# A change to a kernel

A Trainium2 kernel in raw Bass. Each change is traced through the code before it is run; then its result is given, and at the end why.

## The inputs

From the reference program:

~~~python
D_MODEL = 1024
BATCH = 1
SEQ = 2048
DEPTH = 2
DEC_BATCH = 8
DEC_SEQ = 4
PAST_LEN = 2048
PAGE_SIZE = 128
MIX_WIDTH = D_MODEL
RWKV_WIDTH = MIX_WIDTH // 2
RWKV_HEAD_DIM = 64
RWKV_HEADS = RWKV_WIDTH // RWKV_HEAD_DIM
DECAY_RANK = 64
ICLR_RANK = 64
DIFF_WIDTH = MIX_WIDTH - RWKV_WIDTH
DIFF_HEAD_DIM = 64
DIFF_K_DIM = 2 * DIFF_HEAD_DIM
DIFF_V_DIM = 2 * DIFF_HEAD_DIM
DIFF_HEADS = DIFF_WIDTH // DIFF_V_DIM
DIFF_QK = DIFF_HEADS * DIFF_K_DIM
SHIFT_COLS = 3 * RWKV_WIDTH + DECAY_RANK + ICLR_RANK
IN_COLS = SHIFT_COLS + RWKV_WIDTH + 2 * DIFF_QK + DIFF_WIDTH + DIFF_WIDTH
Q_BLOCK = 128
RMS_EPS = 1e-6
SUBLN_EPS = 1e-5
GN_EPS = 64e-5
kernel_name = "hymba_rwkv7_diffattn_step"
~~~

The reference program's inputs, by name, type and shape:

~~~text
x_prompt: float32 [1, 2048, 1024]
x_sample: float32 [8, 4, 1024]
cache_k: float32 [2, 160, 128, 4, 128]
cache_v: float32 [2, 160, 128, 4, 128]
page_table: int32 [8, 16]
state_rwkv: float32 [2, 8, 8, 64, 64]
state_shift: float32 [2, 8, 1664]
norm_w: float32 [2, 1024]
w_in: float32 [2, 1024, 4224]
shift_mu: float32 [2, 1664]
decay_w0: float32 [2, 512]
decay_lora_b: float32 [2, 64, 512]
iclr_a0: float32 [2, 512]
iclr_lora_b: float32 [2, 64, 512]
key_k: float32 [2, 512]
key_a: float32 [2, 512]
bonus_r_k: float32 [2, 8, 64]
lnx_w: float32 [2, 512]
lnx_b: float32 [2, 512]
lam_q1: float32 [2, 64]
lam_k1: float32 [2, 64]
lam_q2: float32 [2, 64]
lam_k2: float32 [2, 64]
subln_w: float32 [2, 128]
w_out: float32 [2, 1024, 1024]
final_norm_w: float32 [1024]
~~~

## The kernel

This version passes the check below. Parts that the changes do not touch are left out, as marked.

~~~python
import math
from contextlib import ExitStack
import concourse.bass as bass
from concourse import mybir
from concourse.alu_op_type import AluOpType as ALU
ACT = mybir.ActivationFunctionType
AX = mybir.AxisListType
F32 = mybir.dt.float32
F32R = mybir.dt.float32r
I32 = mybir.dt.int32
P = 128
ARENA = 49000
D = 1024
KT = D // P
SEQ = 2048
NS = 32
TOK = SEQ + NS
DEPTH = 2
COLS = 4224
CB = COLS // P
NT = SEQ // P
GRP = 512
RMS_EPS = 1e-6
GN_EPS = 64e-5
RW = 512
TG = 416
CH = 64
NC = GRP // CH
C_LINKS = 2 * 16 + 2 * 16 + 5
LEVELS = (2, 4, 8, 16, 32)
DECAY = math.exp(-0.5)
HEADS = 4
SUBLN_EPS = 1e-5
BLOCKS = [i // 4 + 1 for i in range(NT)]
FIRST = [sum(BLOCKS[:i]) for i in range(NT + 1)]
Q_ROW, K_ROW, V_ROW, DG_ROW = 2176, 2688, 3200, 3712
NEG = -1e30
N_PHYS = 160
GATE_ROW = 3 * RW + 2 * 64
class Mark:
    def __init__(self, sem, per, unit=1, credit=0):
        self.sem, self.per, self.unit, self.credit, self.j = sem, per, unit, credit, 0
    def inc(self, ins):
        ins.then_inc(self.sem, self.unit)
        self.j += 1
    def link(self, eng, n, ins):
        self.inc(ins)
        self.wait(eng, n, self.j)
    def wait(self, eng, n, j):
        assert 0 < j <= self.per
        eng.wait_ge(self.sem, (n * self.per + j + self.credit) * self.unit)
        if eng is Mark.pe and not isinstance(n, int):
            eng.sem_inc(Mark.tick, 1)
    def wait_before(self, eng, n):
        assert self.credit
        eng.wait_ge(self.sem, (n * self.per + self.credit) * self.unit)
    def wait_ge(self, eng, n, j):
        if isinstance(n, int) and n == 0:
            return
        eng.wait_ge(self.sem, ((n - 1) * self.per + j) * self.unit)
    def grant(self, eng):
        eng.sem_inc(self.sem, self.credit * self.unit)
    def close(self):
        assert self.j == self.per, (self.sem, self.j, self.per)
        self.j = 0
class Phases:
    def __init__(self, nc, arrive, go, tick, clear, per_layer):
        self.nc, self.arrive, self.go, self.tick, self.clear, self.per_layer = nc, arrive, go, tick, clear, per_layer
# ... lines 69 to 83 left out
def build(nc, ins, outs):
    x_in, w_in, norm_w = ins["x"], ins["w_in"], ins["norm_w"]
    xcur = nc.dram_tensor("x_cur", (TOK, D), F32, kind="Internal").ap()
    PT = outs["proj_t"]
    ctx = ExitStack()
    with ctx:
        def sb(name, shape, dt=F32):
            return ctx.enter_context(nc.sbuf_tensor(name, shape, dt))
        def ps(name, shape, dt=F32):
            return ctx.enter_context(nc.psum_tensor(name, shape, dt))
        def sem(name):
            return ctx.enter_context(nc.semaphore(name))
        psum = ps("psum", [P, 8, 512])
        shared, used = [], [0]
        def phase_sems():
            used[0] = 0
        def psem(name):
            if used[0] == len(shared):
                shared.append(sem(f"phase_sem{used[0]}"))
            used[0] += 1
            return shared[used[0] - 1]
        bank = [psum[:, i, :] for i in range(8)]
        ident = sb("ident", [P, P])
        eps_rms, eps_gn = sb("eps_rms", [P, 1]), sb("eps_gn", [P, 1])
        with nc.sbuf_tensor("h_parts", [P, 2, KT, TOK], F32R) as h_parts, nc.sbuf_tensor("w_parts", [P, 3, 2, KT, P], F32R) as w_parts:
# ... lines 109 to 111 left out
            def __init__(self):
                self.at = 0
            def __call__(self, *dims):
                n = math.prod(dims)
                v = arena[:, self.at:self.at + n]
                self.at += n
                assert self.at <= ARENA, self.at
                if len(dims) == 1:
                    return v
                names = "abcd"[:len(dims)]
                return v.rearrange("p (%s) -> p %s" % (" ".join(names), " ".join(names)), **dict(zip(names, dims)))
        cv = Carve()
        h_hi, h_lo = h_parts[:, 0], h_parts[:, 1]
        w_hi, w_lo = [[w_parts[:, u, i] for u in range(3)] for i in range(2)]
        cv.at = split_a
# ... lines 127 to 130 left out
        cv.at = resident
# ... lines 132 to 141 left out
        MT = nc.dram_tensor("mixed_t", (D, TOK), F32, kind="Internal").ap()
        cv = Carve()
# ... lines 144 to 146 left out
        SMB, SMK = cv(NC, 2, P), cv(NC, 2, P)
# ... lines 148 to 157 left out
        X, XT, Yl = cv(NC, P), cv(NC, P), cv(NC, P)
        V_tok, MV, Uv, U, WT = cv(NC, CH), cv(NC, CH), cv(NC, CH), cv(NC, CH), cv(NC, P)
        Z = cv(4, 2, CH)
# ... lines 161 to 163 left out
        r_sems = []
        def mark(name, per, unit=1, credit=0):
            m = Mark(psem("r_" + name), per, unit, credit)
            r_sems.append(m.sem)
            return m
        NL = len(LEVELS)
# ... lines 170 to 192 left out
        def units(eng, pair):
            pair(None, (0, 0, 0))
            with eng.Fori(0, 3) as tg:
                for cb in range(4):
                    pair((tg * 4 + cb, cb, tg), (tg * 4 + (cb + 1), (cb + 1) % 4, tg + (cb + 1) // 4))
            for cb in range(4):
                pair((12 + cb, cb, 3), (13 + cb, cb + 1, 3) if cb < 3 else None)
        def dyn(start, n):
            return slice(start, start + n) if isinstance(start, int) else bass.ds(start, n)
        def rwkv_sync(sp, l):
            for dst, src in ((mS, "mS"), (mR, "mR"), (mX1, "mX1"), (mL, "mL"), (ones_b, "ones_b")):
                sp.dma_start(dst, ins[src]).then_inc(r_cst, 16)
            sp.dma_start(prm[:, :, :], ins["prm"][bass.ds(l * 4, 4)].rearrange("c p k -> p c k")).then_inc(r_cst, 16)
            sp.dma_start(lwp[:, :, :, :], ins["lorap"][bass.ds(l, 1)].rearrange("l p c a k -> (l p) c a k")).then_inc(r_cst, 16)
            def pair(s_, p_):
                if p_ is None:
                    return
                n, cb, tg = p_
                if cb == 0:
                    free_lora.wait_before(sp, tg)
                    sp.dma_start(rawl[:, :], PT[bass.ds(l * COLS + 12 * P, P), dyn(tg * GRP, GRP + 1)]).then_inc(r_inl, 16)
                free_raw.wait_before(sp, n)
                for j in (1, 0, 2):
                    sp.dma_start(raw[:, j, :], PT[bass.ds(l * COLS + (j * RW + cb * P), P), dyn(tg * GRP, GRP + 1)]).then_inc(r_in, 16)
                pD.wait_ge(sp, n, sD_SG)
                sp.dma_start(gate[:, :], PT[bass.ds(l * COLS + (GATE_ROW + cb * P), P), dyn(tg * GRP + 1, GRP)]).then_inc(r_g, 16)
# ... lines 219 to 352 left out
        def rwkv_vector(dve, l):
# ... lines 354 to 365 left out
                def mixed(out, j, mu, prev):
                    pA.wait(dve, n, j)
                    return dve.scalar_tensor_tensor(out, prev, prm[:, cb, mu:mu + 1], cop[:, mu, :], ALU.mult, ALU.add)
# ... lines 369 to 424 left out
            def chain(s_, c, half):
                n, cb, tg = s_
                if half == 0:
                    uP.wait(dve, n, c + 1)
                    uD.inc(dve.tensor_tensor(U[:, c, :], bank[0][:, c * CH:(c + 1) * CH], Uv[:, c, :], ALU.add))
                else:
                    zP.wait(dve, n, c + 1)
                    if c:
                        zD.wait(dve, n, c)
                    zD.inc(dve.scalar_tensor_tensor(Z[:, cb, (c + 1) % 2, :], Z[:, cb, c % 2, :], E[:, cb % 2, c, CH:CH + 1],
                                                    bank[1][:, c * CH:(c + 1) * CH], ALU.mult, ALU.add))
# ... lines 436 to 465 left out
            def pair(s_, p_):
# ... lines 467 to 477 left out
                if p_:
# ... lines 479 to 490 left out
                    for v in range(NL):
# ... lines 492 to 496 left out
                        for g in range(2):
                            xP.wait(dve, n, 2 * v + g + 1)
                            dst = X if v < NL - 1 else XT
                            if v < NL - 1:
                                xt_ok.wait(dve, n, 2 * v + g + 1) if v == 0 else xx.wait(dve, n, 2 * v - 1 + g)
                            else:
                                xt_ok.wait(dve, n, 2 * v + g + 1)
# ... lines 504 to 554 left out
            def group(g, out, lhs, rhs, first=0):
                for c in range(4 * g, 4 * g + 4):
                    mm = pe.matmul(out[:, (c - 4 * g) * P:(c - 4 * g + 1) * P], lhs(c), rhs(c), start=True, stop=True)
                return mm
            def turn(g, out, src):
                for c in range(4 * g, 4 * g + 4):
                    mm = pe.transpose(out[:, (c - 4 * g) * P:(c - 4 * g + 1) * P], src(c), ident[:, :])
                return mm
# ... lines 563 to 574 left out
                def out_turn():
                    fD.wait(pe, s_[0], F_YN)
                    if p_:
                        bkE.wait(pe, p_[0], 1)
                    for c in range(NC):
                        mm = pe.transpose(bank[6 + c // 4][0:64, (c % 4) * P:(c % 4 + 1) * P], yc[:, c * CH:(c + 1) * CH], ident[:, :])
                    fP.inc(mm)
# ... lines 582 to 646 left out
        cv = Carve()
        phase_sems()
        kT, qz, vT, vtok = cv(SEQ), cv(2, SEQ), cv(SEQ), cv(NT, P)
        cg, csg, cmix = cv(SEQ), cv(SEQ), cv(SEQ)
        S = cv(2, 2, SEQ)
        PT_ = cv(2, NT, P)
        O, osq = cv(NT, P), cv(P)
        mxp, nm, l12, cc_, ssq, fs = cv(2, 8), cv(2, 2), cv(NT, 2), cv(4), cv(NT), cv(NT)
        lam, lamv, sub = cv(4, 64), cv(8), cv(4)
        dmask = cv(P)
        c_lv = psem("c_lv")
        c_sems = [c_lv]
        def cmark(name, per, unit=1, credit=0):
            m = Mark(psem("c_" + name), per, unit, credit)
            c_sems.append(m.sem)
            return m
        NB = FIRST[NT]
        c_in = cmark("in", 5, 16)
        c_cst, c_z, c_lam, c_sto = [cmark(n, 1) for n in ("cst", "zero", "lam", "store")]
        vt_ok, ve_ok = cmark("v_turned", 4), cmark("v_out", 4)
        s_ok, se_ok = cmark("scores", NB), cmark("scores_out", NB)
        mx_ok, ex_ok, cb_ok = cmark("max", NT), cmark("exp", NT), cmark("diff", NT)
        pt_ok, pa_ok, pd_ok = cmark("turned", NB), cmark("turned_act", NB // 2), cmark("turned_dve", NB // 2)
        pv_ok, o_ok, on_ok = cmark("pv", NT), cmark("o_out", NT), cmark("o_scaled", 1)
        rt_ok, ot_ok, oe_ok = cmark("root", 1), cmark("o_turned", 4), cmark("head", 4, credit=4)
        gt_ok, sg_ok = cmark("gate_tanh", 1), cmark("gate", 1)
        cl = cmark("dve_chain", C_LINKS)
        def attn_sync(sp, l):
            sp.dma_start(dmask[:, :], ins["dmask"]).then_inc(c_cst.sem, 16)
            sp.dma_start(lam[:, :, :], ins["lam"][bass.ds(l, 1)].rearrange("l p a b -> (l p) a b")).then_inc(c_cst.sem, 16)
            sp.dma_start(sub[:, 0:3], ins["sub"][bass.ds(l, 1)].rearrange("l p a -> (l p) a")).then_inc(c_cst.sem, 16)
            c_z.wait(sp, 0, 1)
            with sp.Fori(0, HEADS) as h:
                oe_ok.wait_before(sp, h)
                base = l * COLS + h * P
                for dst, row, n in ((kT[:, :], K_ROW, P), (qz[0:64, 0, :], Q_ROW, 64), (qz[64:128, 1, :], Q_ROW + 64, 64), (vT[:, :], V_ROW, P), (cg[:, :], DG_ROW, P)):
                    sp.dma_start(dst, PT[bass.ds(base + row, n), 1:SEQ + 1]).then_inc(c_in.sem, 16)
        def attn_scalar(act, l):
            act.wait_ge(c_lam.sem, 1)
            act.activation(lamv[:, 2:4], lamv[:, 0:2], ACT.Exp).then_inc(c_lam.sem, 1)
            with act.Fori(0, HEADS) as h:
                for g in range(4):
                    vt_ok.wait(act, h, g + 1)
                    ve_ok.inc(act.activation(vtok[:, 4 * g:4 * g + 4, :], bank[4 + g % 2].rearrange("p (c t) -> p c t", c=4), ACT.Copy))
                gt_ok.inc(act.activation(csg[:, :], cg[:, :], ACT.Tanh, scale=0.5))
                def back(i):
                    for g in range(BLOCKS[i]):
                        G = FIRST[i] + g
                        if G % 2 == 0:
                            pt_ok.wait(act, h, G + 1)
                            w = min(4, i + 1 - 4 * g)
                            pa_ok.inc(act.activation(PT_[:, i % 2, 4 * g:4 * g + w, :], bank[4][:, 0:w * P].rearrange("p (c t) -> p c t", t=P), ACT.Copy))
                    pv_ok.wait(act, h, i + 1)
                    act.activation(O[:, i, :], bank[6][:, 0:P], ACT.Copy)
                    o_ok.inc(act.activation(osq[:, :], bank[6][:, 0:P], ACT.Square, accum_out=ssq[:, i:i + 1]))
                for i in range(NT + 1):
                    if i < NT:
                        mx_ok.wait(act, h, i + 1)
                        w = (i + 1) * P
                        for a in range(2):
                            e = act.activation(S[:, i % 2, a, 0:w], S[:, i % 2, a, 0:w], ACT.Exp, bias=nm[:, i % 2, a:a + 1], accum_out=l12[:, i, a:a + 1])
                        ex_ok.inc(e)
                    if i:
                        back(i - 1)
                rt_ok_in = on_ok
                cl.wait(act, h, C_LINKS - 1)
                rt_ok.inc(act.activation(fs[:, :], fs[:, :], ACT.Sqrt))
                oe_ok.wait(act, h, 4)
                act.dma_start(MT[bass.ds(RW + h * P, P), 0:SEQ], cmix[:, :]).then_inc(c_sto.sem, 16)
                for m in (ve_ok, gt_ok, pa_ok, o_ok, ex_ok, rt_ok):
                    m.close()
            act.wait_ge(c_sto.sem, 16 * 5)
        def attn_vector(dve, l):
            oe_ok.grant(dve)
# ... lines 721 to 725 left out
            lk(dve.tensor_tensor(lam[:, 0:2, :], lam[:, 0:2, :], lam[:, 2:4, :], ALU.mult), 1)
            dve.tensor_reduce(lamv[:, 0:2], lam[:, 0:2, :], AX.X, ALU.add).then_inc(c_lam.sem, 1)
            dve.wait_ge(c_lam.sem, 2)
            lk(dve.tensor_tensor(lamv[:, 4:5], lamv[:, 3:4], lamv[:, 2:3], ALU.subtract), 2)
# ... lines 730 to 732 left out
            with dve.Fori(0, HEADS) as h:
                def back(i):
                    w = (i + 1) * P
                    ex_ok.wait(dve, h, i + 1)
                    cl.link(dve, h, dve.reciprocal(cc_[:, 0:1], l12[:, i, 1:2]))
                    cl.link(dve, h, dve.tensor_scalar(cc_[:, 1:2], cc_[:, 0:1], l12[:, i, 0:1], lamv[:, 5:6], ALU.mult, ALU.mult))
                    cb_ok.inc(dve.scalar_tensor_tensor(S[:, i % 2, 0, 0:w], S[:, i % 2, 1, 0:w], cc_[:, 1:2], S[:, i % 2, 0, 0:w], ALU.mult, ALU.add))
                    for g in range(BLOCKS[i]):
                        G = FIRST[i] + g
                        if G % 2:
                            pt_ok.wait(dve, h, G + 1)
                            q = min(4, i + 1 - 4 * g)
                            pd_ok.inc(dve.tensor_copy(PT_[:, i % 2, 4 * g:4 * g + q, :], bank[5][:, 0:q * P].rearrange("p (c t) -> p c t", t=P)))
                for i in range(NT + 1):
                    if i < NT:
                        if i > 1:
                            pt_ok.wait(dve, h, FIRST[i - 1])
                        nb, wl = BLOCKS[i], (i % 4) * P
                        for j in range(nb):
                            J = FIRST[i] + j
                            s_ok.wait(dve, h, J + 1)
                            w = GRP if j < nb - 1 else wl
                            for a in range(2):
                                ps_ = bank[2 * (J % 2) + a]
                                if w:
                                    x_ = dve.tensor_scalar(S[:, i % 2, a, j * GRP:j * GRP + w], ps_[:, 0:w], 0.125, NEG, ALU.mult, ALU.max, accum_out=mxp[:, a, j:j + 1])
                                if j == nb - 1:
                                    x_ = dve.scalar_tensor_tensor(S[:, i % 2, a, i * P:(i + 1) * P], ps_[:, w:w + P], 0.125, dmask[:, :], ALU.mult, ALU.add)
                            se_ok.inc(x_)
                        se_ok.wait(dve, h, FIRST[i + 1])
                        nm_n = nb if wl else nb - 1
                        cl.link(dve, h, dve.tensor_reduce(mxp[:, :, nm_n:nm_n + 1], S[:, i % 2, :, i * P:(i + 1) * P], AX.X, ALU.max))
                        cl.link(dve, h, dve.tensor_reduce(nm[:, i % 2, :], mxp[:, :, 0:nm_n + 1], AX.X, ALU.max))
                        mx_ok.inc(dve.tensor_scalar(nm[:, i % 2, :], nm[:, i % 2, :], -1.0, None, ALU.mult))
                    if i == 1:
                        gt_ok.wait(dve, h, 1)
                        sg_ok.inc(dve.scalar_tensor_tensor(csg[:, :], csg[:, :], 1.0, cg[:, :], ALU.add, ALU.mult))
                    if i:
                        back(i - 1)
                o_ok.wait(dve, h, NT)
                cl.link(dve, h, dve.tensor_tensor(fs[:, :], l12[:, :, 0], l12[:, :, 0], ALU.mult))
                cl.link(dve, h, dve.tensor_scalar(fs[:, :], fs[:, :], SUBLN_EPS * P, None, ALU.mult))
                cl.link(dve, h, dve.tensor_tensor(fs[:, :], fs[:, :], ssq[:, :], ALU.add))
# ... lines 776 to 778 left out
                on_ok.inc(dve.tensor_tensor(O[:, :, :], O[:, :, :], fs[:, :].unsqueeze(2).to_broadcast([P, NT, P]), ALU.mult))
                dve.wait_ge(c_sto.sem, (h + 1) * 16)
                sg_ok.wait(dve, h, 1)
# ... lines 782 to 784 left out
                for m in (se_ok, mx_ok, cb_ok, pd_ok, on_ok, sg_ok, oe_ok, cl):
                    m.close()
        def attn_tensor(pe, l):
            with pe.Fori(0, HEADS) as h:
                pe.wait_ge(c_in.sem, (h + 1) * 80)
                for g in range(4):
                    if g > 1:
                        ve_ok.wait(pe, h, g - 1)
                    for c in range(4):
                        mm = pe.transpose(bank[4 + g % 2][:, c * P:(c + 1) * P], vT[:, (4 * g + c) * P:(4 * g + c + 1) * P], ident[:, :])
                    vt_ok.inc(mm)
                def back(i):
                    if i == 0:
                        ve_ok.wait(pe, h, 4)
                    cb_ok.wait(pe, h, i + 1)
                    for g in range(BLOCKS[i]):
                        G = FIRST[i] + g
                        if G >= 2:
                            (pa_ok if G % 2 == 0 else pd_ok).wait(pe, h, G // 2)
                        for c in range(min(4, i + 1 - 4 * g)):
                            k = 4 * g + c
                            mm = pe.transpose(bank[4 + G % 2][:, c * P:(c + 1) * P], S[:, i % 2, 0, k * P:(k + 1) * P], ident[:, :])
                        pt_ok.inc(mm)
                    if i:
                        o_ok.wait(pe, h, i)
                    for g in range(BLOCKS[i]):
                        G = FIRST[i] + g
                        (pa_ok if G % 2 == 0 else pd_ok).wait(pe, h, G // 2 + 1)
                        for c in range(min(4, i + 1 - 4 * g)):
                            k = 4 * g + c
                            mm = pe.matmul(bank[6][:, 0:P], PT_[:, i % 2, k, :], vtok[:, k, :], start=(k == 0), stop=(k == i))
                    pv_ok.inc(mm)
                for i in range(NT + 1):
                    if i < NT:
                        for j in range(BLOCKS[i]):
                            J = FIRST[i] + j
                            w = min(GRP, (i + 1) * P - j * GRP)
                            if J >= 2:
                                se_ok.wait(pe, h, J - 1)
                            for a in range(2):
                                mm = pe.matmul(bank[2 * (J % 2) + a][:, 0:w], qz[:, a, i * P:(i + 1) * P], kT[:, j * GRP:j * GRP + w], start=True, stop=True)
                            s_ok.inc(mm)
                    if i:
                        back(i - 1)
                on_ok.wait(pe, h, 1)
                for g in range(4):
                    if g > 1:
                        oe_ok.wait(pe, h, g - 1)
                    for c in range(4):
                        mm = pe.transpose(bank[4 + g % 2][:, c * P:(c + 1) * P], O[:, 4 * g + c, :], ident[:, :])
                    ot_ok.inc(mm)
                for m in (vt_ok, s_ok, pt_ok, pv_ok, ot_ok):
                    m.close()
        cv = Carve()
# ... lines 839 to 846 left out
        def dslice(t, n):
            return slice(t * P, t * P + n) if isinstance(t, int) else bass.ds(t * P, n)
        def each_tile(eng, tile):
            with eng.Fori(0, NT // 2) as i:
                for u in range(2):
                    tile(i, i * 2 + u, u, P)
            tile(NT // 2, NT, 0, NS)
        def out_sync(sp, l):
            sp.dma_start(wo[:, :, :], ins["w_out"][bass.ds(l, 1)].rearrange("l p k n -> (l p) k n")).then_inc(d_cst, 16)
            sp.dma_start(fw[:, :], ins["fw"]).then_inc(d_cst, 16)
            def tile(i, t, u, n):
                sp.wait_ge(d_y, t + 1)
                sp.dma_start(mt[u][:, :, 0:n], MT[:, dslice(t, n)].rearrange("(k p) t -> p k t", p=P)).then_inc(d_mt[u], 16)
                sp.wait_ge(d_xs[u], (i + 1) * 16)
                sp.dma_start(xo[0:n, u, :], xcur[dslice(t, n), :]).then_inc(d_mt[u], 16)
            each_tile(sp, tile)
        def out_scalar(act, l):
            for s_ in d_xs + d_ys:
                act.sem_inc(s_, 16)
            def tile(i, t, u, n):
                act.wait_ge(d_res, t + 1)
                act.dma_start(xcur[dslice(t, n), :], xo[0:n, u, :]).then_inc(d_xs[u], 16)
                act.activation(osq2[0:n, :], xo[0:n, u, :], ACT.Square, accum_out=ost2[0:n, u:u + 1]).then_inc(d_ssq, 1)
                act.wait_ge(d_ssq, t + 1)
                act.activation(ost2[0:n, 2 + u:3 + u], ost2[0:n, u:u + 1], ACT.Sqrt, bias=eps_rms[0:n, :], scale=1.0 / D).then_inc(d_rt, 1)
                act.wait_ge(d_y, t + 3)
                act.dma_start(outs["y"][dslice(t, n), :], yo[0:n, u, :]).then_inc(d_ys[u], 16)
            each_tile(act, tile)
            for u in range(2):
                act.wait_ge(d_xs[u], 16 * (NT // 2 + 2 - u))
                act.wait_ge(d_ys[u], 16 * (NT // 2 + 2 - u))
        def out_vector(dve, l):
            dve.sem_inc(d_y, 2)
            dve.wait_ge(d_cst, 32)
            def tile(i, t, u, n):
                dve.wait_ge(d_mt[u], (i + 1) * 32)
                dve.wait_ge(d_mm, t + 1)
                for q in range(2):
                    r_ = dve.tensor_tensor(xo[0:n, u, q * GRP:(q + 1) * GRP], bank[2 * u + q][0:n, :], xo[0:n, u, q * GRP:(q + 1) * GRP], ALU.add)
                r_.then_inc(d_res, 1)
                dve.wait_ge(d_rt, t + 1)
                dve.reciprocal(ost2[0:n, 4 + u:5 + u], ost2[0:n, 2 + u:3 + u]).then_inc(d_rc, 1)
                dve.wait_ge(d_rc, t + 1)
                dve.wait_ge(d_ys[u], (i + 1) * 16)
                dve.scalar_tensor_tensor(yo[0:n, u, :], xo[0:n, u, :], ost2[0:n, 4 + u:5 + u], fw[0:n, :], ALU.mult, ALU.mult).then_inc(d_y, 1)
            each_tile(dve, tile)
        def out_tensor(pe, l):
            pe.wait_ge(d_cst, 32)
            pe.sem_inc(d_res, 0) if False else None
            def tile(i, t, u, n):
                pe.wait_ge(d_mt[u], (i + 1) * 32)
                pe.wait_ge(d_y, t + 1)
                for q in range(2):
                    for k in range(KT):
                        mm = pe.matmul(bank[2 * u + q][0:n, :], mt[u][:, k, 0:n], wo[:, k, q * GRP:(q + 1) * GRP], start=(k == 0), stop=(k == KT - 1))
                mm.then_inc(d_mm, 1)
            each_tile(pe, tile)
        cv = Carve()
# ... lines 905 to 922 left out
        T_IN = 16 * 17
        bcast = lambda v, n: v.unsqueeze(2).to_broadcast([P, v.shape[1], n])
        grp = lambda v: v.rearrange("p c (b t) -> p (c b) t", t=4)
        A_TW, A_ZW, A_ZA, A_NRM, A_E, A_EI, A_GT, A_AV, A_BK, A_MV, A_WT, A_UT, A_U, A_Y, A_SQ, A_RS = range(1, 17)
        P_Z, P_SS, P_BO, P_AV, P_SC, P_MAB, P_BK, P_MV, P_Y, P_XT, P_WT, P_UT, P_U, P_YD, P_ZN, P_MU, P_VAR = range(1, 18)
        def rsmp_sync(sp, l):
            lo_ = l * COLS
            for dst, src in ((t_raw[:, :, :], PT[bass.ds(lo_, 13 * P), SEQ + 1:].rearrange("(j p) t -> p j t", p=P)),
                             (t_prev[:, :, :], ins["prev"][bass.ds(l, 1)].rearrange("l p j b -> (l p) j b")),
                             (t_mu[:, :], ins["mu13"][bass.ds(l, 1)].rearrange("l p j -> (l p) j")),
                             (t_gate[:, :, :], PT[bass.ds(lo_ + GATE_ROW, RW), SEQ + 1:].rearrange("(j p) t -> p j t", p=P)),
                             (t_prm[:, :, :], ins["prm"][bass.ds(l * 4, 4)].rearrange("c p k -> p c k")),
                             (t_lw[:, :, :], ins["lora"][bass.ds(l * 4, 4)].rearrange("c p k -> p c k")),
                             (t_Z[:, :, :, :], ins["z0"][bass.ds(l, 1)].rearrange("l p c b v -> (l p) c b v")),
                             (t_mS[0:64], ins["tmS"]), (t_mR[:, :], ins["tmR"]), (t_mX[0:NS], ins["tmX"]), (t_eye[0:NS, :], ins["eye"][0:NS, 0:NS]),
                             (t_bm[0:64], ins["tbm"]), (t_ones[:, :], ins["ones_b"]), (t_mean[:, :], ins["mean_b"])):
                sp.dma_start(dst, src).then_inc(t_in, 16)
        def rsmp_scalar(act, l):
            N_IN = 16 * 14
            act.wait_ge(t_in, N_IN)
            act.wait_ge(t_d, 4)
            act.activation(t_tw[0:64, :], t_dif[0:64, 12, :], ACT.Tanh).then_inc(t_a, 1)
            act.wait_ge(t_d, 5)
            act.activation(t_zw[:, :, :], t_zw[:, :, :], ACT.Tanh, scale=0.5).then_inc(t_a, 1)
            act.wait_ge(t_d, 6)
            act.activation(t_ta[:, :, :], t_ta[:, :, :], ACT.Tanh, scale=0.5).then_inc(t_a, 1)
            act.wait_ge(t_p, P_SS)
            act.activation(t_rn[:, :, :], bank[2][:, 0:P].rearrange("p (c t) -> p c t", c=4), ACT.Sqrt).then_inc(t_a, 1)
            act.wait_ge(t_d, 8)
            act.activation(t_E[:, :, :, 1:5].rearrange("p c b t -> p (c b) t"), t_L[:, :].rearrange("p (g t) -> p g t", t=4), ACT.Exp).then_inc(t_a, 1)
            act.activation(t_Ei[:, :, :], t_L[:, :].rearrange("p (c t) -> p c t", c=4), ACT.Exp, scale=-1.0).then_inc(t_a, 1)
            act.activation(t_sg[:, :, :], t_gate[:, :, :], ACT.Tanh, scale=0.5).then_inc(t_a, 1)
            act.wait_ge(t_p, P_AV)
            act.activation(t_AVt[0:64, :, :], bank[4][0:64].rearrange("p (c t) -> p c t", c=4), ACT.Copy).then_inc(t_a, 1)
# ... lines 957 to 968 left out
            act.wait_ge(t_d, T_YC)
            act.activation(t_ys[:, :, :], t_yc[:, :, :], ACT.Square).then_inc(t_a, 1)
            act.wait_ge(t_p, P_VAR)
            act.activation(t_rs[:, :, :], bank[1][:, 0:P].rearrange("p (c t) -> p c t", c=4), ACT.Sqrt, bias=eps_gn[:, :]).then_inc(t_a, 1)
            act.wait_ge(t_d, T_ZN)
            act.dma_start(outs["ss"][bass.ds(l * RW, RW)].rearrange("(c p) b v -> p c b v", p=P), t_Zn[:, :, :, :]).then_inc(t_sto, 16)
            act.wait_ge(t_d, T_END)
            act.dma_start(MT[0:RW, SEQ:TOK].rearrange("(c p) t -> p c t", p=P), t_mix[:, :, :]).then_inc(t_sto, 16)
            act.wait_ge(t_sto, 32)
        T_YC, T_ZN, T_END = 37, 36, 46
        def rsmp_vector(dve, l):
            k = [0]
            def step(ins_, hold=True):
                k[0] += 1
                ins_.then_inc(t_d, 1)
                if hold:
                    dve.wait_ge(t_d, k[0])
                return k[0]
# ... lines 987 to 1058 left out
        def rsmp_gpsimd(pool, l):
            pool.wait_ge(t_in, 16 * 14)
            pool.memset(t_E[:, :, :, 0:1], 1.0)
            pool.wait_ge(t_d, 4)
            pool.tensor_tensor(t_kkr[:, :, :], t_dif[:, 4:8, :], bcast(t_prm[:, :, 6], NS), ALU.mult).then_inc(t_g, 1)
            pool.wait_ge(t_g, 1)
            pool.tensor_tensor(t_sq[:, :, :], t_kkr[:, :, :], t_kkr[:, :, :], ALU.mult).then_inc(t_g, 1)
            pool.wait_ge(t_d, 24)
            for a in range(2):
                g_ = pool.tensor_tensor(t_BKh[:, :, a, :].rearrange("p c (b t) -> p c b t", t=4), t_BK[:, :, a, :].rearrange("p c (b t) -> p c b t", t=4),
                                        t_E[:, :, :, 4:5].to_broadcast([P, 4, 8, 4]), ALU.mult)
            g_.then_inc(t_g, 1)
# ... lines 1071 to 1153 left out
        cv = Carve()
        phase_sems()
        PG, NP, KS = 128, SEQ // 128, 8
# ... lines 1157 to 1165 left out
        def umark(name, per, unit=1, credit=0):
            m = Mark(psem("u_" + name), per, unit, credit)
            u_sems.append(m.sem)
            return m
# ... lines 1170 to 1196 left out
            def wait_free(sp, b, p):
                sp.wait_ge(kt_ok.sem, b * NP + (p + 1))
# ... lines 1199 to 1246 left out
            def lk(ins_, hold=True):
                n_[0] += 1
                ins_.then_inc(u_lv.sem, 1)
                if hold:
                    dve.wait_ge(u_lv.sem, n_[0])
# ... lines 1252 to 1313 left out
                def scores(g):
                    kea.wait(pe, b, 2 * g + 2)
                    ked.wait(pe, b, 2 * g + 2)
                    for h in range(4):
                        mm = pe.matmul(bank[4 + g][0:NS, :], qb[:, h, :], kTs[:, g % 2, h, :], start=(h == 0), stop=(h == 3))
                    sc2.inc(mm)
# ... lines 1320 to 1356 left out
        def tcols(t, n):
            return slice(t * P, t * P + n) if isinstance(t, int) else bass.ds(t * P, n)
# ... lines 1359 to 1394 left out
                def tile(i, t, u, n):
                    act.wait_ge(a_xs[u], (i + 1) * 16)
                    act.activation(sqj[0:n, :], xt[0:n, u, :], ACT.Square, accum_out=st[0:n, u:u + 1]).then_inc(a_ssq, 1)
                    act.wait_ge(a_ssq, t + 1)
                    act.activation(st[0:n, 2 + u:3 + u], st[0:n, u:u + 1], ACT.Sqrt, bias=eps_rms[0:n, :], scale=1.0 / D).then_inc(a_var, 1)
                    act.wait_ge(a_rstd, t + 1)
                    act.wait_ge(a_tr, (t + 1) * 2)
                    act.activation(ht[0:n, u, :], xt[0:n, u, :], ACT.Copy, scale=st[0:n, 4 + u:5 + u]).then_inc(a_h, 1)
                    for q in range(2):
                        act.wait_ge(a_tr, t * 2 + (q + 1 + 4))
                        act.activation(h_hi[:, 4 * q:4 * q + 4, tcols(t, n)], bank[2 * u + q].rearrange("p (k t) -> p k t", k=4)[:, :, 0:n], ACT.Copy).then_inc(a_hi, 1)
# ... lines 1406 to 1468 left out
                def tile(t, u, n):
                    dve.wait_ge(a_var, t + 1)
                    dve.reciprocal(st[0:n, 4 + u:5 + u], st[0:n, 2 + u:3 + u]).then_inc(a_rstd, 1)
                    for q in range(2):
                        dve.wait_ge(a_hi, t * 2 + (q + 1))
                        dve.tensor_tensor(h_lo[:, 4 * q:4 * q + 4, tcols(t, n)], bank[2 * u + q].rearrange("p (k t) -> p k t", k=4)[:, :, 0:n],
                                          h_hi[:, 4 * q:4 * q + 4, tcols(t, n)].bitcast(F32), ALU.subtract).then_inc(a_ev, 1)
# ... lines 1476 to 1506 left out
                def tile(t, u, n):
                    pe.wait_ge(a_h, t + 3)
                    for q in range(2):
                        pe.wait_ge(a_ev, t * 2 + (q + 1))
                        for k in range(4):
                            mm = pe.transpose(bank[2 * u + q][:, k * P:k * P + n], ht[0:n, u, (4 * q + k) * P:(4 * q + k + 1) * P], ident[0:n, 0:n])
                        mm.then_inc(a_tr, 1)
# ... lines 1514 to 1545 left out
_OUT = {"proj_t": (DEPTH * COLS, TOK + 1), "y": (TOK, D), "sp": (DEPTH * 512, 64), "ss": (DEPTH * 512, 8, 64)}
def kernel(**inputs):
# ... lines 1548 to 1557 left out
    per = [mu[:, :RW], mu[:, RW:2 * RW], mu[:, 2 * RW:3 * RW], np.tile(mu[:, 3 * RW:], (1, 4)), f["decay_w0"], f["iclr_a0"],
# ... lines 1559 to 1564 left out
    s_, t_ = np.arange(CH)[:, None], np.arange(CH)[None, :]
    c_ = lambda a: np.asarray(a, np.float32)
    arr["mS"] = c_(np.tile(np.concatenate([s_ <= t_, s_ < t_], 1), (2, 1)))
    arr["mR"] = c_(np.tile(np.arange(GRP) % CH != 0, (P, 1)))
# ... lines 1569 to 1590 left out
    s_, t_ = np.arange(NS)[:, None], np.arange(NS)[None, :]
    same = s_ // 4 == t_ // 4
    arr["tmS"] = c_(np.tile(np.concatenate([same & (s_ <= t_), same & (s_ < t_)], 1), (2, 1)))
    arr["tmR"] = c_(np.tile(np.arange(P) % 4 != 0, (P, 1)))
# ... lines 1595 to 1597 left out
    arr["tbm"] = c_(np.tile(np.arange(NS)[:, None] // 4 == np.arange(8)[None, :], (2, 1)))
# ... lines 1599 to 1601 left out
    row = np.arange(NS)[:, None, None]
    col, bb = np.arange(NS)[None, None, :], np.arange(8)[None, :, None]
    arr["nmask"] = c_(np.where((col // 4 == bb) & (col % 4 <= row % 4), 0.0, NEG))
    arr["fold"] = c_(np.tile(np.eye(16), (2, 1)))
# ... lines 1606 to 1610 left out
    for n, a in arr.items():
        a = np.ascontiguousarray(a)
        arrays["in_" + n] = a
        ins[n] = nc.dram_tensor("in_" + n, a.shape, mybir.dt.from_np(a.dtype), kind="ExternalInput").ap()
    for n, s in _OUT.items():
        outs[n] = nc.dram_tensor("out_" + n, s, F32, kind="ExternalOutput").ap()
# ... lines 1617 to 1630 left out
~~~

## The check

Each version is built for the chip and then run in the instruction-level simulator with its race detector on. The run must end, and the outputs must be finite and agree with the reference within bounds. A version can fail by a data race, a semaphore race, a deadlock, NaN or inf, wrong values, a read of memory that it has not written, or a refusal by the build. The simulator fills memory that was never written with NaN and refuses most reads of bytes that still belong to an earlier tile.

## Change 1, to the kernel above

~~~diff
--- before.py
+++ after.py
@@ -31,7 +31,8 @@
 DECAY = math.exp(-0.5)
 HEADS = 4
 SUBLN_EPS = 1e-5
-BLOCKS = [i // 4 + 1 for i in range(NT)]
+ORDER = [t for i in range(NT // 2) for t in (i, NT - 1 - i)]
+BLOCKS = [i // 4 + 1 for i in ORDER]
 FIRST = [sum(BLOCKS[:i]) for i in range(NT + 1)]
 Q_ROW, K_ROW, V_ROW, DG_ROW = 2176, 2688, 3200, 3712
 NEG = -1e30
@@ -648,10 +649,10 @@
         phase_sems()
         kT, qz, vT, vtok = cv(SEQ), cv(2, SEQ), cv(SEQ), cv(NT, P)
         cg, csg, cmix = cv(SEQ), cv(SEQ), cv(SEQ)
-        S = cv(2, 2, SEQ)
+        S = cv(3, 2, SEQ)
         PT_ = cv(2, NT, P)
         O, osq = cv(NT, P), cv(P)
-        mxp, nm, l12, cc_, ssq, fs = cv(2, 8), cv(2, 2), cv(NT, 2), cv(4), cv(NT), cv(NT)
+        mxp, nm, l12, cc_, ssq, fs = cv(2, 2, 8), cv(2, 2), cv(NT, 2), cv(2, 2), cv(NT), cv(NT)
         lam, lamv, sub = cv(4, 64), cv(8), cv(4)
         dmask = cv(P)
         c_lv = psem("c_lv")
@@ -661,13 +662,14 @@
             c_sems.append(m.sem)
             return m
         NB = FIRST[NT]
-        c_in = cmark("in", 5, 16)
+        c_kq, c_v, c_g = cmark("in_kq", 3, 16), cmark("in_v", 1, 16), cmark("in_gate", 1, 16)
+        free_kq, free_v, free_g = cmark("kq_free", 1, credit=1), cmark("v_free", 1, credit=1), cmark("g_free", 1, credit=1)
         c_cst, c_z, c_lam, c_sto = [cmark(n, 1) for n in ("cst", "zero", "lam", "store")]
         vt_ok, ve_ok = cmark("v_turned", 4), cmark("v_out", 4)
         s_ok, se_ok = cmark("scores", NB), cmark("scores_out", NB)
         mx_ok, ex_ok, cb_ok = cmark("max", NT), cmark("exp", NT), cmark("diff", NT)
-        pt_ok, pa_ok, pd_ok = cmark("turned", NB), cmark("turned_act", NB // 2), cmark("turned_dve", NB // 2)
-        pv_ok, o_ok, on_ok = cmark("pv", NT), cmark("o_out", NT), cmark("o_scaled", 1)
+        pt_ok, pa_ok = cmark("turned", NB), cmark("turned_out", NB)
+        pv_ok, o_ok, on_ok = cmark("pv", NT), cmark("o_out", NT), cmark("o_scaled", 4)
         rt_ok, ot_ok, oe_ok = cmark("root", 1), cmark("o_turned", 4), cmark("head", 4, credit=4)
         gt_ok, sg_ok = cmark("gate_tanh", 1), cmark("gate", 1)
         cl = cmark("dve_chain", C_LINKS)
@@ -677,38 +679,50 @@
             sp.dma_start(sub[:, 0:3], ins["sub"][bass.ds(l, 1)].rearrange("l p a -> (l p) a")).then_inc(c_cst.sem, 16)
             c_z.wait(sp, 0, 1)
             with sp.Fori(0, HEADS) as h:
-                oe_ok.wait_before(sp, h)
                 base = l * COLS + h * P
-                for dst, row, n in ((kT[:, :], K_ROW, P), (qz[0:64, 0, :], Q_ROW, 64), (qz[64:128, 1, :], Q_ROW + 64, 64), (vT[:, :], V_ROW, P), (cg[:, :], DG_ROW, P)):
-                    sp.dma_start(dst, PT[bass.ds(base + row, n), 1:SEQ + 1]).then_inc(c_in.sem, 16)
+                def rows(row, n):
+                    return PT[bass.ds(base + row, n), 1:SEQ + 1]
+                free_v.wait_before(sp, h)
+                sp.dma_start(vT[:, :], rows(V_ROW, P)).then_inc(c_v.sem, 16)
+                free_kq.wait_before(sp, h)
+                for dst, row, n in ((qz[0:64, 0, :], Q_ROW, 64), (qz[64:128, 1, :], Q_ROW + 64, 64), (kT[:, :], K_ROW, P)):
+                    sp.dma_start(dst, rows(row, n)).then_inc(c_kq.sem, 16)
+                free_g.wait_before(sp, h)
+                sp.dma_start(cg[:, :], rows(DG_ROW, P)).then_inc(c_g.sem, 16)
         def attn_scalar(act, l):
             act.wait_ge(c_lam.sem, 1)
             act.activation(lamv[:, 2:4], lamv[:, 0:2], ACT.Exp).then_inc(c_lam.sem, 1)
             with act.Fori(0, HEADS) as h:
                 for g in range(4):
                     vt_ok.wait(act, h, g + 1)
-                    ve_ok.inc(act.activation(vtok[:, 4 * g:4 * g + 4, :], bank[4 + g % 2].rearrange("p (c t) -> p c t", c=4), ACT.Copy))
-                gt_ok.inc(act.activation(csg[:, :], cg[:, :], ACT.Tanh, scale=0.5))
-                def back(i):
-                    for g in range(BLOCKS[i]):
-                        G = FIRST[i] + g
-                        if G % 2 == 0:
+                    ve_ok.inc(act.activation(vtok[:, 4 * g:4 * g + 4, :], bank[6 + g % 2].rearrange("p (c t) -> p c t", c=4), ACT.Copy))
+                def exp(s_, a):
+                    i = ORDER[s_]
+                    if a == 0:
+                        mx_ok.wait(act, h, s_ + 1)
+                    w = (i + 1) * P
+                    return act.activation(S[:, s_ % 3, a, 0:w], S[:, s_ % 3, a, 0:w], ACT.Exp, bias=nm[:, s_ % 2, a:a + 1], accum_out=l12[:, i, a:a + 1])
+                for s_ in range(NT + 2):
+                    exps = [0, 1] if 1 <= s_ <= NT else []
+                    nb = BLOCKS[s_ - 2] if s_ >= 2 else 0
+                    for j in range(max(nb, 2)):
+                        if exps:
+                            e = exp(s_ - 1, exps.pop(0))
+                            if not exps:
+                                ex_ok.inc(e)
+                        if j < nb:
+                            G, i = FIRST[s_ - 2] + j, ORDER[s_ - 2]
                             pt_ok.wait(act, h, G + 1)
-                            w = min(4, i + 1 - 4 * g)
-                            pa_ok.inc(act.activation(PT_[:, i % 2, 4 * g:4 * g + w, :], bank[4][:, 0:w * P].rearrange("p (c t) -> p c t", t=P), ACT.Copy))
-                    pv_ok.wait(act, h, i + 1)
-                    act.activation(O[:, i, :], bank[6][:, 0:P], ACT.Copy)
-                    o_ok.inc(act.activation(osq[:, :], bank[6][:, 0:P], ACT.Square, accum_out=ssq[:, i:i + 1]))
-                for i in range(NT + 1):
-                    if i < NT:
-                        mx_ok.wait(act, h, i + 1)
-                        w = (i + 1) * P
-                        for a in range(2):
-                            e = act.activation(S[:, i % 2, a, 0:w], S[:, i % 2, a, 0:w], ACT.Exp, bias=nm[:, i % 2, a:a + 1], accum_out=l12[:, i, a:a + 1])
-                        ex_ok.inc(e)
-                    if i:
-                        back(i - 1)
-                rt_ok_in = on_ok
+                            w = min(4, i + 1 - 4 * j)
+                            pa_ok.inc(act.activation(PT_[:, s_ % 2, 4 * j:4 * j + w, :], bank[4 + G % 2][:, 0:w * P].rearrange("p (c t) -> p c t", t=P), ACT.Copy))
+                    if s_ >= 2:
+                        i = ORDER[s_ - 2]
+                        pv_ok.wait(act, h, s_ - 1)
+                        act.activation(O[:, i, :], bank[6 + s_ % 2][:, 0:P], ACT.Copy)
+                        o_ok.inc(act.activation(osq[:, :], bank[6 + s_ % 2][:, 0:P], ACT.Square, accum_out=ssq[:, i:i + 1]))
+                    if s_ == 3:
+                        act.wait_ge(c_g.sem, (h + 1) * 16)
+                        gt_ok.inc(act.activation(csg[:, :], cg[:, :], ACT.Tanh, scale=0.5))
                 cl.wait(act, h, C_LINKS - 1)
                 rt_ok.inc(act.activation(fs[:, :], fs[:, :], ACT.Sqrt))
                 oe_ok.wait(act, h, 4)
@@ -717,7 +731,8 @@
                     m.close()
             act.wait_ge(c_sto.sem, 16 * 5)
         def attn_vector(dve, l):
-            oe_ok.grant(dve)
+            for m in (oe_ok, free_kq, free_v, free_g):
+                m.grant(dve)
             dve.sem_inc(c_sto.sem, 16)
             dve.memset(qz[64:128, 0, :], 0.0)
             c_z.inc(dve.memset(qz[0:64, 1, :], 0.0))
@@ -731,103 +746,111 @@
             lk(dve.tensor_scalar(sub[:, 3:4], sub[:, 0:1], sub[:, 2:3], 0.5, ALU.mult, ALU.mult), 4)
             dve.sem_inc(tick, 1)
             with dve.Fori(0, HEADS) as h:
-                def back(i):
-                    w = (i + 1) * P
-                    ex_ok.wait(dve, h, i + 1)
-                    cl.link(dve, h, dve.reciprocal(cc_[:, 0:1], l12[:, i, 1:2]))
-                    cl.link(dve, h, dve.tensor_scalar(cc_[:, 1:2], cc_[:, 0:1], l12[:, i, 0:1], lamv[:, 5:6], ALU.mult, ALU.mult))
-                    cb_ok.inc(dve.scalar_tensor_tensor(S[:, i % 2, 0, 0:w], S[:, i % 2, 1, 0:w], cc_[:, 1:2], S[:, i % 2, 0, 0:w], ALU.mult, ALU.add))
-                    for g in range(BLOCKS[i]):
-                        G = FIRST[i] + g
-                        if G % 2:
-                            pt_ok.wait(dve, h, G + 1)
-                            q = min(4, i + 1 - 4 * g)
-                            pd_ok.inc(dve.tensor_copy(PT_[:, i % 2, 4 * g:4 * g + q, :], bank[5][:, 0:q * P].rearrange("p (c t) -> p c t", t=P)))
-                for i in range(NT + 1):
-                    if i < NT:
-                        if i > 1:
-                            pt_ok.wait(dve, h, FIRST[i - 1])
-                        nb, wl = BLOCKS[i], (i % 4) * P
+                def scores_out(s_, j):
+                    i, nb, J = ORDER[s_], BLOCKS[s_], FIRST[s_] + j
+                    s_ok.wait(dve, h, J + 1)
+                    w = GRP if j < nb - 1 else (i % 4) * P
+                    for a in range(2):
+                        ps_ = bank[2 * (J % 2) + a]
+                        if w:
+                            x_ = dve.tensor_scalar(S[:, s_ % 3, a, j * GRP:j * GRP + w], ps_[:, 0:w], 0.125, NEG, ALU.mult, ALU.max, accum_out=mxp[:, s_ % 2, a, j:j + 1])
+                        if j == nb - 1:
+                            x_ = dve.scalar_tensor_tensor(S[:, s_ % 3, a, i * P:(i + 1) * P], ps_[:, w:w + P], 0.125, dmask[:, :], ALU.mult, ALU.add)
+                    se_ok.inc(x_)
+                for s_ in range(NT + 1):
+                    if s_ < NT:
+                        i, nb = ORDER[s_], BLOCKS[s_]
+                        if s_ > 2:
+                            pt_ok.wait(dve, h, FIRST[s_ - 2])
                         for j in range(nb):
-                            J = FIRST[i] + j
-                            s_ok.wait(dve, h, J + 1)
-                            w = GRP if j < nb - 1 else wl
-                            for a in range(2):
-                                ps_ = bank[2 * (J % 2) + a]
-                                if w:
-                                    x_ = dve.tensor_scalar(S[:, i % 2, a, j * GRP:j * GRP + w], ps_[:, 0:w], 0.125, NEG, ALU.mult, ALU.max, accum_out=mxp[:, a, j:j + 1])
-                                if j == nb - 1:
-                                    x_ = dve.scalar_tensor_tensor(S[:, i % 2, a, i * P:(i + 1) * P], ps_[:, w:w + P], 0.125, dmask[:, :], ALU.mult, ALU.add)
-                            se_ok.inc(x_)
-                        se_ok.wait(dve, h, FIRST[i + 1])
-                        nm_n = nb if wl else nb - 1
-                        cl.link(dve, h, dve.tensor_reduce(mxp[:, :, nm_n:nm_n + 1], S[:, i % 2, :, i * P:(i + 1) * P], AX.X, ALU.max))
-                        cl.link(dve, h, dve.tensor_reduce(nm[:, i % 2, :], mxp[:, :, 0:nm_n + 1], AX.X, ALU.max))
-                        mx_ok.inc(dve.tensor_scalar(nm[:, i % 2, :], nm[:, i % 2, :], -1.0, None, ALU.mult))
-                    if i == 1:
+                            scores_out(s_, j)
+                        n_ = nb if i % 4 else nb - 1
+                        se_ok.wait(dve, h, FIRST[s_ + 1])
+                        cl.link(dve, h, dve.tensor_reduce(mxp[:, s_ % 2, :, n_:n_ + 1], S[:, s_ % 3, :, i * P:(i + 1) * P], AX.X, ALU.max))
+                        cl.link(dve, h, dve.tensor_reduce(nm[:, s_ % 2, :], mxp[:, s_ % 2, :, 0:n_ + 1], AX.X, ALU.max))
+                        mx_ok.inc(dve.tensor_scalar(nm[:, s_ % 2, :], nm[:, s_ % 2, :], -1.0, None, ALU.mult))
+                    if s_ == 5:
                         gt_ok.wait(dve, h, 1)
-                        sg_ok.inc(dve.scalar_tensor_tensor(csg[:, :], csg[:, :], 1.0, cg[:, :], ALU.add, ALU.mult))
-                    if i:
-                        back(i - 1)
-                o_ok.wait(dve, h, NT)
+                        sg_ok.link(dve, h, dve.scalar_tensor_tensor(csg[:, :], csg[:, :], 1.0, cg[:, :], ALU.add, ALU.mult))
+                        dve.sem_inc(free_g.sem, 1)
+                    if s_:
+                        t_, i = s_ - 1, ORDER[s_ - 1]
+                        w = (i + 1) * P
+                        ex_ok.wait(dve, h, s_)
+                        cl.link(dve, h, dve.reciprocal(cc_[:, t_ % 2, 0:1], l12[:, i, 1:2]))
+                        cl.link(dve, h, dve.tensor_scalar(cc_[:, t_ % 2, 1:2], cc_[:, t_ % 2, 0:1], l12[:, i, 0:1], lamv[:, 5:6], ALU.mult, ALU.mult))
+                        cb_ok.inc(dve.scalar_tensor_tensor(S[:, t_ % 3, 0, 0:w], S[:, t_ % 3, 1, 0:w], cc_[:, t_ % 2, 1:2], S[:, t_ % 3, 0, 0:w], ALU.mult, ALU.add))
                 cl.link(dve, h, dve.tensor_tensor(fs[:, :], l12[:, :, 0], l12[:, :, 0], ALU.mult))
                 cl.link(dve, h, dve.tensor_scalar(fs[:, :], fs[:, :], SUBLN_EPS * P, None, ALU.mult))
+                o_ok.wait(dve, h, NT)
                 cl.link(dve, h, dve.tensor_tensor(fs[:, :], fs[:, :], ssq[:, :], ALU.add))
                 cl.link(dve, h, dve.tensor_scalar(fs[:, :], fs[:, :], 1.0 / P, None, ALU.mult))
                 rt_ok.wait(dve, h, 1)
                 cl.link(dve, h, dve.reciprocal(fs[:, :], fs[:, :]))
-                on_ok.inc(dve.tensor_tensor(O[:, :, :], O[:, :, :], fs[:, :].unsqueeze(2).to_broadcast([P, NT, P]), ALU.mult))
+                for g in range(4):
+                    on_ok.inc(dve.tensor_tensor(O[:, 4 * g:4 * g + 4, :], O[:, 4 * g:4 * g + 4, :], fs[:, 4 * g:4 * g + 4].unsqueeze(2).to_broadcast([P, 4, P]), ALU.mult))
                 dve.wait_ge(c_sto.sem, (h + 1) * 16)
-                sg_ok.wait(dve, h, 1)
                 for g in range(4):
                     ot_ok.wait(dve, h, g + 1)
                     oe_ok.inc(dve.scalar_tensor_tensor(cmix[:, g * GRP:(g + 1) * GRP], bank[4 + g % 2], sub[:, 3:4], csg[:, g * GRP:(g + 1) * GRP], ALU.mult, ALU.mult))
-                for m in (se_ok, mx_ok, cb_ok, pd_ok, on_ok, sg_ok, oe_ok, cl):
+                for m in (se_ok, mx_ok, cb_ok, on_ok, sg_ok, oe_ok, cl):
                     m.close()
         def attn_tensor(pe, l):
             with pe.Fori(0, HEADS) as h:
-                pe.wait_ge(c_in.sem, (h + 1) * 80)
+                def scores(s_, j):
+                    i, J = ORDER[s_], FIRST[s_] + j
+                    w = min(GRP, (i + 1) * P - j * GRP)
+                    if J >= 2:
+                        se_ok.wait(pe, h, J - 1)
+                    for a in range(2):
+                        mm = pe.matmul(bank[2 * (J % 2) + a][:, 0:w], qz[:, a, i * P:(i + 1) * P], kT[:, j * GRP:j * GRP + w], start=True, stop=True)
+                    s_ok.inc(mm)
+                def turn_map(s_, j):
+                    i, G = ORDER[s_], FIRST[s_] + j
+                    if j == 0:
+                        cb_ok.wait(pe, h, s_ + 1)
+                    if G >= 2:
+                        pa_ok.wait(pe, h, G - 1)
+                    for c in range(min(4, i + 1 - 4 * j)):
+                        k = 4 * j + c
+                        mm = pe.transpose(bank[4 + G % 2][:, c * P:(c + 1) * P], S[:, s_ % 3, 0, k * P:(k + 1) * P], ident[:, :])
+                    pt_ok.inc(mm)
+                def values(s_, j):
+                    i, G = ORDER[s_], FIRST[s_] + j
+                    if j == 0 and s_ > 1:
+                        o_ok.wait(pe, h, s_ - 1)
+                    pa_ok.wait(pe, h, G + 1)
+                    for c in range(min(4, i + 1 - 4 * j)):
+                        k = 4 * j + c
+                        mm = pe.matmul(bank[6 + s_ % 2][:, 0:P], PT_[:, s_ % 2, k, :], vtok[:, k, :], start=(k == 0), stop=(k == i))
+                    if j == BLOCKS[s_] - 1:
+                        pv_ok.inc(mm)
+                c_v.wait(pe, h, 1)
                 for g in range(4):
                     if g > 1:
                         ve_ok.wait(pe, h, g - 1)
                     for c in range(4):
-                        mm = pe.transpose(bank[4 + g % 2][:, c * P:(c + 1) * P], vT[:, (4 * g + c) * P:(4 * g + c + 1) * P], ident[:, :])
+                        mm = pe.transpose(bank[6 + g % 2][:, c * P:(c + 1) * P], vT[:, (4 * g + c) * P:(4 * g + c + 1) * P], ident[:, :])
                     vt_ok.inc(mm)
-                def back(i):
-                    if i == 0:
+                vt_ok.wait(pe, h, 4)
+                pe.sem_inc(free_v.sem, 1)
+                c_kq.wait(pe, h, 3)
+                for s_ in range(NT + 2):
+                    new, old = (BLOCKS[s_] if s_ < NT else 0), (BLOCKS[s_ - 2] if s_ >= 2 else 0)
+                    if s_ == 2:
                         ve_ok.wait(pe, h, 4)
-                    cb_ok.wait(pe, h, i + 1)
-                    for g in range(BLOCKS[i]):
-                        G = FIRST[i] + g
-                        if G >= 2:
-                            (pa_ok if G % 2 == 0 else pd_ok).wait(pe, h, G // 2)
-                        for c in range(min(4, i + 1 - 4 * g)):
-                            k = 4 * g + c
-                            mm = pe.transpose(bank[4 + G % 2][:, c * P:(c + 1) * P], S[:, i % 2, 0, k * P:(k + 1) * P], ident[:, :])
-                        pt_ok.inc(mm)
-                    if i:
-                        o_ok.wait(pe, h, i)
-                    for g in range(BLOCKS[i]):
-                        G = FIRST[i] + g
-                        (pa_ok if G % 2 == 0 else pd_ok).wait(pe, h, G // 2 + 1)
-                        for c in range(min(4, i + 1 - 4 * g)):
-                            k = 4 * g + c
-                            mm = pe.matmul(bank[6][:, 0:P], PT_[:, i % 2, k, :], vtok[:, k, :], start=(k == 0), stop=(k == i))
-                    pv_ok.inc(mm)
-                for i in range(NT + 1):
-                    if i < NT:
-                        for j in range(BLOCKS[i]):
-                            J = FIRST[i] + j
-                            w = min(GRP, (i + 1) * P - j * GRP)
-                            if J >= 2:
-                                se_ok.wait(pe, h, J - 1)
-                            for a in range(2):
-                                mm = pe.matmul(bank[2 * (J % 2) + a][:, 0:w], qz[:, a, i * P:(i + 1) * P], kT[:, j * GRP:j * GRP + w], start=True, stop=True)
-                            s_ok.inc(mm)
-                    if i:
-                        back(i - 1)
-                on_ok.wait(pe, h, 1)
+                    for j in range(max(new, old + 2)):
+                        if j < new:
+                            scores(s_, j)
+                        if 1 <= j <= old:
+                            turn_map(s_ - 2, j - 1)
+                        if 2 <= j <= old + 1:
+                            values(s_ - 2, j - 2)
+                    if s_ == NT - 1:
+                        s_ok.wait(pe, h, NB)
+                        pe.sem_inc(free_kq.sem, 1)
                 for g in range(4):
+                    on_ok.wait(pe, h, g + 1)
                     if g > 1:
                         oe_ok.wait(pe, h, g - 1)
                     for c in range(4):
~~~

### Trace

1. The diff in order, effects only.
 - ORDER = 0,15,1,14,...,7,8; BLOCKS and FIRST now go by step, not by tile.
 - S has 3 slots; mxp and cc_ have two each.
 - c_in splits into c_kq (3 DMAs), c_v, c_g, with free_kq, free_v, free_g (credit 1). pd_ok goes, pa_ok counts NB, on_ok counts 4.
 - attn_sync: loads gated by the free marks; `oe_ok.wait_before` removed.
 - attn_scalar: V goes out of banks 6/7, all map copies are on ACT, two values banks, gate tanh at step 3.
 - attn_vector: three extra grants, scores_out on S[s%3], gate product at step 5, O scaled in 4 groups.
 - attn_tensor: maps and values run two steps behind the scores; frees after the V turns and at step 15.

2. Counts. BLOCKS = 1,4,1,4,1,4,1,4,2,3,2,3,2,3,2,3, so NB = 40 as before. Each mark per head: se_ok, s_ok, pt_ok, pa_ok 40. mx_ok 16. ex_ok at steps 1..16 = 16. cb_ok at 1..16 = 16. o_ok and pv_ok at 2..17 = 16. on_ok, ot_ok, oe_ok 4. cl: 2 per step for the maxima plus 2 for cc_ = 64, plus five on fs = 69 = C_LINKS; link 68 is the 1/P scale, which `cl.wait(act, h, C_LINKS - 1)` wants. Every close() holds.

3. Space: 10240 (kT, qz, vT, vtok) + 6144 + S 12288 + PT_ 4096 + O, osq 2176 + about 500 = roughly 35.4K elements against ARENA 49000. Shapes: mxp[:, b, a, j:j+1] is [P,1]; n_ is at most 4 for i=15 (nb 4), inside 8. For i=0, n_=0 and only the diagonal column is written and read. For i=4, nb=2, n_=1: column 0 comes from accum_out, column 1 from the reduce. No unwritten column is read.

4. Does a removed wait leave the loads open? `oe_ok.wait_before(sp, h)` guarded vT, kT, qz and cg.
 - vT: read only by the 16 transposes. `vt_ok.wait(pe, h, 4)` precedes `pe.sem_inc(free_v.sem, 1)`, and sp waits for h+1: head 0 needs 1 (grant), head 1 needs 2.
 - kT, qz: `s_ok.wait(pe, h, NB)` at step 15, after all 40 blocks were issued, then the increment. The zero halves of qz are not loaded over, and c_z is still waited on first.
 - cg: read by ACT tanh (gt_ok) and by DVE's product; `sg_ok.link` waits for the latter before free_g rises.
 The three c_kq DMAs are waited on at 48(h+1), the full sum; the next head's cannot start before free_kq, which PE raises after that wait. So no partial count of a later DMA can satisfy it.

5. The same removed wait indirectly kept PE off banks 4/5 while DVE read the O turns of the previous head. Does turn_map(0,0) collide? It has no pa wait for G=0,1, but `cb_ok.wait(pe, h, 1)` comes first, and that increment is on a DVE instruction behind the four oe_ok ones; VectorE is strict FIFO and between them DVE waits on its own se_ok and cl increments. Bank 5 at G=1 waits for cb_ok 2. Covered. V turns now go to 6/7: the last readers are ACT's O and Square, covered by o_ok 16 → on_ok → PE. Scores on banks 0-3: DVE's last score reads precede on_ok.

6. Bank 6+s%2 in one head. Step 2: `ve_ok.wait(pe, h, 4)` before values(0) on bank 6; values(1) on 7. For values(2), o_ok 1 (tile step 0 out); for values(15), o_ok 14 (step 13 out). ACT at loop step s reads 6+s%2, which equals 6+(s-2)%2. Only one accumulation group is open per bank, and interleaved scores and turns write other banks, so start on them does not clear its bits.

7. Map banks: G on 4+G%2, turn waits pa G-1, i.e. block G-2 out. ACT waits pt G+1. Both use the same parity now that ACT does both.

8. S slots. DVE step 3 writes slot 0: pt_ok FIRST[1] = 1, step 0 turned. Step 15 writes slot 0 again: FIRST[13], through step 12. The exp of step s-3 is covered by ex_ok, and its diff by the same pt_ok wait, since PE waits for cb_ok before it turns that map. At a new head steps 0-2 lack a pt wait, but DVE waited for o_ok 16. nm slot: the write at step s follows ex_ok(s-1), exp of step s-2 done. PT_ slot: ACT writes step t after `pv_ok.wait(act, h, s_ - 1)` of its previous loop step, which covers values(t-1), hence t-2.

9. Deadlock question at loop step s, middle trip s=3 (new 4 blocks, step 1's map 4 blocks). PE: scores(3,0), scores(3,1) need se_ok at most FIRST[3]=6, given in DVE step 2. turn_map(1,0) needs cb_ok 2, which DVE gives in step 2 after ex_ok 2. ACT gives ex_ok 2 in its step 2 after exp(1,0), copy G=0, exp(1,1). Copy G=0 needs turn_map(0,0), in PE step 2 at j=1, behind `ve_ok.wait(pe, h, 4)` and scores(2,0), which needs se_ok from DVE step 1. No loop. scores(3,2) needs se_ok 7, from DVE step 3, whose pt wait is FIRST[1]=1, done in PE step 2. ACT's pv wait for step 1 needs PE j=5, which depends on ACT copies already ahead of it in order. First trips s=0,1 issue scores only. Last: s=17, new 0, old 3, range 5 covers values j=4 → block 2. Fine.

10. Gate order: ACT tanh at step 3 waits c_g; that load is granted at head 0 at once. DVE waits gt_ok at step 5, and ACT step 3 needs nothing from DVE beyond step 2. Does csg get overwritten early next head? ACT passed oe_ok 4 first. O, ssq and l12 have the same protection; fs is DVE-ordered after reciprocal.

11. Tail. l12 reads follow ex_ok 16; ssq's and O's follow o_ok 16, moved but still ahead. O group g is scaled, then PE waits on_ok g+1 and DVE meanwhile writes other groups. DVE finishes all on_ok before waiting on ot_ok; PE's oe_ok waits are for g-1. cmix still waits on c_sto.

12. Values: qz columns, mask column, O, ssq and l12 use i = ORDER; slots use s. Causal widths follow i. ORDER is a permutation, so results match. Operands: tensor_scalar and Copy have a single PSUM source, legal. Uses of FIRST or the phase clear in left-out lines are not visible.

13. Forecast: nothing failed. The riskiest new access is turn_map(0,0) into bank 4 across heads, closed by `cb_ok.wait(pe, h, s_ + 1)`; next is the S slot reuse, closed by `pt_ok.wait(dve, h, FIRST[s_ - 2])`. A pass is expected.

Verdict before the run: it passes the check (chance of passing: 90 in 100).

### Result

The version passed the check.

## Why change 1 passed

A near version failed with a data race:

~~~text
PsumBankConflict: PSUM bank conflict (core 0): PE WRITE(psum) and the earlier DVE READ(psum) both use PSUM bank 4, partitions 0-31, and nothing orders them: the earlier instruction is DVE instruction #1468 and engine PE is only synchronized with DVE instructions through #1467.
[cut]
~~~

From that version to this one:

~~~diff
--- before.py
+++ after.py
@@ -696,5 +696,5 @@
                 for g in range(4):
                     vt_ok.wait(act, h, g + 1)
-                    ve_ok.inc(act.activation(vtok[:, 4 * g:4 * g + 4, :], bank[4 + g % 2].rearrange("p (c t) -> p c t", c=4), ACT.Copy))
+                    ve_ok.inc(act.activation(vtok[:, 4 * g:4 * g + 4, :], bank[6 + g % 2].rearrange("p (c t) -> p c t", c=4), ACT.Copy))
                 def exp(s_, a):
                     i = ORDER[s_]
@@ -831,5 +831,5 @@
                         ve_ok.wait(pe, h, g - 1)
                     for c in range(4):
-                        mm = pe.transpose(bank[4 + g % 2][:, c * P:(c + 1) * P], vT[:, (4 * g + c) * P:(4 * g + c + 1) * P], ident[:, :])
+                        mm = pe.transpose(bank[6 + g % 2][:, c * P:(c + 1) * P], vT[:, (4 * g + c) * P:(4 * g + c + 1) * P], ident[:, :])
                     vt_ok.inc(mm)
                 vt_ok.wait(pe, h, 4)
~~~

The easiest place to break is the start of a head. Removing `oe_ok.wait_before(sp, h)` lets the next `vT` load start once the earlier V turns are done (`pe.sem_inc(free_v.sem, 1)`). PE can then issue V turns while DVE still reads banks 4 and 5 in the previous head's four `oe_ok.inc(...)` instructions.

PE's last wait there, at `g` = 3, covers only the first two of those reads. The third reads bank 4. This fits the near version's message: PE was synchronized through DVE #1467, and #1468 was not covered. The differing lines are the V transposes and their ACT copies, in `bank[4 + g % 2]` there and `bank[6 + g % 2]` here.

Banks 6 and 7 were last read by ACT's Copy and Square. Their `o_ok` 16 is awaited by DVE before it scales `O`, and PE waits for `on_ok` before the V turns. Bank 4 is next written by `turn_map(0, 0)`, after `cb_ok.wait(pe, h, s_ + 1)`. That increment sits on a DVE instruction behind all four reads in a strict FIFO queue.

The deciding rule is in the PSUM page of the Trainium skill and in the message: two engines must be ordered when they touch one bank and quadrant. In the old kernel the removed wait held back the `vT` load, which PE awaited through `c_in`.

On a chip. No chip run of this version is shown, and a pass in the simulator leaves that open.

The trace in hindsight. The forecast was right. Step 5 decided it: it named the protection lost on banks 4 and 5, the move of the V turns to 6 and 7, and the `cb_ok` wait that covers the first map turn.

Step 10 is false in "ACT step 3 needs nothing from DVE beyond step 2". Its second map copy needs `turn_map(1, 1)`, which PE issues after `scores(3, 2)`. That waits for `se_ok` 7, given in DVE step 3, as step 9 itself found. No cycle follows, since DVE first waits for `gt_ok` in step 5.

The pass settles the doubts about slots and deadlock for the simulator. Step 12 left open uses in left-out lines.

To carry over. When a load's wait for the end of the previous loop trip is replaced by narrower per-buffer frees, list the PSUM banks that the old wait also kept apart. For each, find the wait that now orders the last reader of one trip before the first writer of the next.
